# A change to a kernel

A Trainium2 kernel in Tile. Each change is traced through the code before it is run; then its result is given, and at the end why.

## The reference

~~~python
import jax, jax.numpy as jnp
from jax import lax
import numpy as np
D_MODEL = 1024
BATCH = 1
SEQ = 1024
DEPTH = 1
N_HEADS = 8
HEAD_DIM = 64
ATTN_WIDTH = N_HEADS * HEAD_DIM
IDX_HEADS = 8
IDX_DIM = 64
TOPK_MAX = 256
Q_BLOCK = 128
POOL_WINDOWS = (2, 4, 8, 16)
POOL_GROUPS = len(POOL_WINDOWS)
POOL_GROUP_DIM = 128
POOL_WIDTH = POOL_GROUPS * POOL_GROUP_DIM
D_FF = 2816
ROPE_THETA = 10000.0
EPS = 1e-6
SPLITS = (ATTN_WIDTH, HEAD_DIM, HEAD_DIM, IDX_HEADS * IDX_DIM, IDX_DIM, IDX_HEADS,
          POOL_WIDTH, D_MODEL, D_MODEL)
D_IN = sum(SPLITS)
SPLIT_POINTS = [int(c) for c in np.cumsum(SPLITS)[:-1]]
kernel_name = "hybrid_dsa_pool_macaron_block"
def rms_norm(x, g):
    xf = x.astype(jnp.float32)
    y = xf * lax.rsqrt(jnp.mean(xf * xf, axis=-1, keepdims=True) + EPS)
    return (y * g.astype(jnp.float32)).astype(x.dtype)
def rope_tables(positions, dim):
    inv_freq = ROPE_THETA ** (-jnp.arange(0, dim, 2, dtype=jnp.float32) / dim)
    ang = positions.astype(jnp.float32)[..., None] * inv_freq
    return jnp.cos(ang), jnp.sin(ang)
def apply_rope(x, cos, sin):
    xf = x.astype(jnp.float32)
    half = xf.shape[-1] // 2
    x1, x2 = xf[..., :half], xf[..., half:]
    return jnp.concatenate([x1 * cos - x2 * sin, x2 * cos + x1 * sin], axis=-1).astype(x.dtype)
def swiglu(h, w1, w3, w2):
    return (jax.nn.silu(h @ w1) * (h @ w3)) @ w2
def dsa_attention(q, k, v, qi, ki, wi, topk):
    B, S = q.shape[0], q.shape[1]
    n_blocks = S // Q_BLOCK
    scale = HEAD_DIM ** -0.5
    idx_scale = (IDX_DIM ** -0.5) * (IDX_HEADS ** -0.5)
    key_pos = jnp.arange(S)
    gather = jax.vmap(lambda t, i: t[i])
    def block(bi):
        start = bi * Q_BLOCK
        qb = lax.dynamic_slice_in_dim(q, start, Q_BLOCK, axis=1)
        qib = lax.dynamic_slice_in_dim(qi, start, Q_BLOCK, axis=1)
        wib = lax.dynamic_slice_in_dim(wi, start, Q_BLOCK, axis=1)
        qpos = start + jnp.arange(Q_BLOCK)
        causal = key_pos[None, :] <= qpos[:, None]
        dots = jnp.einsum('bqhd,bsd->bqhs', qib, ki).astype(jnp.float32)
        score = jnp.einsum('bqhs,bqh->bqs', jax.nn.relu(dots), wib.astype(jnp.float32)) * idx_scale
        score = jnp.where(causal[None], score, -jnp.inf)
        _, sel = lax.top_k(score, topk)
        valid = sel <= qpos[None, :, None]
        ks = gather(k, sel)
        vs = gather(v, sel)
        logits = jnp.einsum('bqhd,bqkd->bqhk', qb, ks).astype(jnp.float32) * scale
        logits = jnp.where(valid[:, :, None, :], logits, -jnp.inf)
        p = jax.nn.softmax(logits, axis=-1).astype(v.dtype)
        return jnp.einsum('bqhk,bqkd->bqhd', p, vs)
    out = lax.map(block, jnp.arange(n_blocks))
    return out.transpose(1, 0, 2, 3, 4).reshape(B, S, N_HEADS * HEAD_DIM)
def multiscale_pool(u, w, b, scale):
    B, S = u.shape[0], u.shape[1]
    ug = u.reshape(B, S, POOL_GROUPS, POOL_GROUP_DIM)
    count_base = jnp.arange(1, S + 1, dtype=jnp.float32)[None, :, None]
    outs = []
    for g, win in enumerate(POOL_WINDOWS):
        xg = ug[:, :, g].astype(jnp.float32)
        c = jnp.cumsum(xg, axis=1)
        lag = jnp.pad(c[:, :-win], ((0, 0), (win, 0), (0, 0)))
        mean = (c - lag) / jnp.minimum(count_base, float(win))
        outs.append(mean - xg)
    pooled = jnp.stack(outs, axis=2).astype(u.dtype)
    mixed = jnp.einsum('bsgc,gcd->bsgd', pooled, w) + b
    return mixed.reshape(B, S, POOL_WIDTH) * scale
def setup_inputs(seed: int = 0) -> dict:
    key = jax.random.key(seed)
    ks = jax.random.split(key, 24)
    L = DEPTH
    f32 = jnp.float32
    def nrm(k, shape, fan_in):
        return jax.random.normal(k, shape, f32) * (fan_in ** -0.5)
    def gain(k, shape):
        return 1.0 + 0.02 * jax.random.normal(k, shape, f32)
    return {
        "x": jax.random.normal(ks[0], (BATCH, SEQ, D_MODEL), f32),
        "positions": jnp.broadcast_to(jnp.arange(SEQ, dtype=jnp.int32), (BATCH, SEQ)),
        "ffn1_norm": gain(ks[1], (L, D_MODEL)),
        "ffn1_w1": nrm(ks[2], (L, D_MODEL, D_FF), D_MODEL),
        "ffn1_w3": nrm(ks[3], (L, D_MODEL, D_FF), D_MODEL),
        "ffn1_w2": nrm(ks[4], (L, D_FF, D_MODEL), D_FF),
        "mix_norm": gain(ks[5], (L, D_MODEL)),
        "w_in": nrm(ks[6], (L, D_MODEL, D_IN), D_MODEL),
        "q_norm": gain(ks[7], (L, HEAD_DIM)),
        "k_norm": gain(ks[8], (L, HEAD_DIM)),
        "pool_w": nrm(ks[9], (L, POOL_GROUPS, POOL_GROUP_DIM, POOL_GROUP_DIM), POOL_GROUP_DIM),
        "pool_b": 0.02 * jax.random.normal(ks[10], (L, POOL_GROUPS, POOL_GROUP_DIM), f32),
        "pool_scale": gain(ks[11], (L, POOL_WIDTH)),
        "proj_attn": nrm(ks[12], (L, ATTN_WIDTH, D_MODEL), ATTN_WIDTH),
        "proj_pool": nrm(ks[13], (L, POOL_WIDTH, D_MODEL), POOL_WIDTH),
        "w_out": nrm(ks[14], (L, D_MODEL, D_MODEL), D_MODEL),
        "ffn2_norm": gain(ks[15], (L, D_MODEL)),
        "ffn2_w1": nrm(ks[16], (L, D_MODEL, D_FF), D_MODEL),
        "ffn2_w3": nrm(ks[17], (L, D_MODEL, D_FF), D_MODEL),
        "ffn2_w2": nrm(ks[18], (L, D_FF, D_MODEL), D_FF),
    }
def reference(x, positions, ffn1_norm, ffn1_w1, ffn1_w3, ffn1_w2, mix_norm, w_in, q_norm, k_norm,
              pool_w, pool_b, pool_scale, proj_attn, proj_pool, w_out,
              ffn2_norm, ffn2_w1, ffn2_w3, ffn2_w2):
    B, S = x.shape[0], x.shape[1]
    topk = min(TOPK_MAX, S // 4)
    cos, sin = rope_tables(positions, HEAD_DIM)
    cos_h, sin_h = cos[:, :, None, :], sin[:, :, None, :]
    for l in range(DEPTH):
        x = x + 0.5 * swiglu(rms_norm(x, ffn1_norm[l]), ffn1_w1[l], ffn1_w3[l], ffn1_w2[l])
        h = rms_norm(x, mix_norm[l])
        z = h @ w_in[l]
        q, k, v, qi, ki, wi, u, g_attn, g_pool = jnp.split(z, SPLIT_POINTS, axis=-1)
        q = apply_rope(rms_norm(q.reshape(B, S, N_HEADS, HEAD_DIM), q_norm[l]), cos_h, sin_h)
        k = apply_rope(rms_norm(k, k_norm[l]), cos, sin)
        qi = apply_rope(qi.reshape(B, S, IDX_HEADS, IDX_DIM), cos_h, sin_h)
        ki = apply_rope(ki, cos, sin)
        y_attn = dsa_attention(q, k, v, qi, ki, wi, topk)
        y_pool = multiscale_pool(u, pool_w[l], pool_b[l], pool_scale[l])
        merged = (jax.nn.sigmoid(g_attn) * (y_attn @ proj_attn[l])
                  + jax.nn.sigmoid(g_pool) * (y_pool @ proj_pool[l]))
        x = x + merged @ w_out[l]
        x = x + 0.5 * swiglu(rms_norm(x, ffn2_norm[l]), ffn2_w1[l], ffn2_w3[l], ffn2_w2[l])
    return x
_drawn_inputs = setup_inputs
def setup_inputs(seed=0):
    import zlib
    import numpy as np
    out = dict(_drawn_inputs(seed))
    spreads = {}
    factors = {'ffn1_norm': 5.604,
     'mix_norm': 4.856,
     'q_norm': 8.0,
     'k_norm': 8.0,
     'pool_b': 5.43,
     'pool_scale': 6.535,
     'ffn2_norm': 7.906}
    for name, (base, spread) in spreads.items():
        noise = np.random.default_rng([zlib.crc32(name.encode()), seed]).standard_normal(out[name].shape)
        drawn = base * np.exp(spread * noise) if base else spread * noise
        out[name] = __import__('jax').numpy.asarray(drawn.astype(out[name].dtype))
    for name, factor in factors.items():
        out[name] = (out[name] * factor).astype(out[name].dtype)
    return out
~~~

## The kernel

This version passes the check below. Parts that the changes do not touch are left out, as marked.

~~~python
import concourse.bass as bass
import concourse.tile as tile
from concourse import mybir
from concourse.masks import make_identity
F32 = mybir.dt.float32
F32R = mybir.dt.float32r
I32 = mybir.dt.int32
F16 = mybir.dt.float16
AF = mybir.ActivationFunctionType
OP = mybir.AluOpType
AX = mybir.AxisListType
S = 1024
D = 1024
FF = 2816
NB = S // 128
ND = D // 128
NF = FF // 128
NPAIR = NF // 2
H = 8
HD = 64
TOPK = 256
C_Q, C_K, C_V, C_QI, C_KI, C_WI, C_U, C_GA, C_GP = 0, 512, 576, 640, 1152, 1216, 1224, 1736, 2760
WINDOWS = (2, 4, 8, 16)
EPS = 1e-6
IDX_SCALE = (64.0 ** -0.5) * (8.0 ** -0.5)
BIG = 1e30
ROUND = 12582912.0
NEWTON = -8192.0
INV_FREQ = [1.0, 0.7498942017555237, 0.5623413324356079, 0.4216965138912201, 0.3162277638912201,
            0.23713737726211548, 0.17782793939113617, 0.1333521455526352, 0.10000000149011612,
            0.0749894231557846, 0.05623413249850273, 0.04216964915394783, 0.03162277489900589,
            0.023713737726211548, 0.017782794311642647, 0.013335213996469975, 0.009999999776482582,
            0.007498942315578461, 0.005623413249850273, 0.0042169648222625256, 0.003162277629598975,
            0.0023713738191872835, 0.0017782794311642647, 0.0013335214462131262, 0.0010000000474974513,
            0.0007498941849917173, 0.000562341301701963, 0.0004216965171508491, 0.0003162277571391314,
            0.00023713737027719617, 0.00017782794020604342, 0.0001333521504420787]
TWO_PI_PIECES = []
_rest = 0x6487ED5110B4611A62633145C06E0E69
_lead = 126 - 123
for _i in range(4):
    _sh = 127 - 12 * (_i + 1)
    _q = _rest >> _sh
    TWO_PI_PIECES.append(float(_q) * 2.0 ** (_lead - 12 * (_i + 1)))
    _rest -= _q << _sh
def rr(ap):
    return ap.bitcast(F32R)
class Block:
    F_END = 71
    R_END = 136
    def __init__(self, tc, ins, out):
        self.tc, self.nc = tc, tc.nc
        self.i, self.out = ins, out
        self.pe_t = self.dv_t = 0.0
        self.bg = None
        self.nps = 0
        self.open = ()
    def cut(self, arena, end, kib, shape):
        n = 1
        for s in shape:
            n *= s
        o = int(round(kib * 256))
        assert o + n <= end * 256, (kib, shape)
        ap = arena[:, o:o + n]
        if len(shape) > 1:
            names = "abcd"[:len(shape)]
            ap = ap.rearrange(f"p ({' '.join(names)}) -> p {' '.join(names)}", **dict(zip(names, shape)))
        return ap
    def f(self, kib, *shape):
        return self.cut(self.fa, self.F_END, kib, shape)
    def r(self, kib, *shape):
        return self.cut(self.ra, self.R_END, kib, shape)
    def ps(self):
        while self.nps % 4 in self.open:
            self.nps += 1
        t = self.psum[:, self.nps % 4]
        self.nps += 1
        return t
    def mm(self, out, lhsT, rhs, start, stop):
        self.nc.tensor.matmul(out, rr(lhsT), rr(rhs), start=start, stop=stop)
        self.pe_t += max(108.0, rhs.free_size() * 0.4219)
    def tp(self, out, in_):
        self.nc.tensor.transpose(out, in_, self.ident)
        self.pe_t += 109.0
    def dve(self, n, fn, *a, **k):
        self.pump()
        self.dv_t = max(self.dv_t, self.pe_t) + 80.0 + 1.06 * n
        fn(*a, **k)
    def pump(self):
        while self.bg is not None and self.dv_t < self.pe_t:
            self.bg_step()
    def bg_step(self):
        c = next(self.bg, None)
        if c is None:
            self.bg = None
        else:
            self.dv_t += c
    def split(self, hi, lo, src, lo_on="dve"):
        nc = self.nc
        nc.scalar.copy(rr(hi), src)
        if lo_on == "dve":
            self.dve(src.free_size(), nc.vector.tensor_tensor, rr(lo), src, hi, op=OP.subtract)
        else:
            nc.gpsimd.tensor_tensor(rr(lo), src, hi, op=OP.subtract)
    def rsqrt_guess(self, y, v, t):
        V = self.nc.vector
        V.tensor_scalar(t.bitcast(I32), v.bitcast(I32), 1, None, op0=OP.logical_shift_right)
        V.tensor_scalar(y.bitcast(I32), t.bitcast(I32), -1.0, float(0x5F3759DF), op0=OP.mult, op1=OP.add)
    def rsqrt(self, y, v, t):
        V = self.nc.vector
        self.rsqrt_guess(y, v, t)
        for c in (3.0, 12.0, 768.0):
            V.tensor_tensor(t, y, y, op=OP.mult)
            V.tensor_tensor(t, t, v, op=OP.mult)
            V.scalar_tensor_tensor(y, t, c, y, op0=OP.subtract, op1=OP.mult)
        self.dv_t += 2200
    def constants(self):
# ... lines 117 to 119 left out
        self.sin = self.f(2.5, 8, 64)
        self.st = self.f(4.5, 128)
        self.cols = self.f(5.0, 128)
        self.inv = self.f(5.5, 32)
        self.cnt = self.f(5.625, 16)
        self.wi = self.f(5.6875, 64)
        self.state = self.f(70, 256)
        make_identity(nc, self.ident)
        for j, v in enumerate(INV_FREQ):
# ... lines 129 to 132 left out
    def small_inputs(self):
        nc = self.nc
        rows = self.f(66, 128)
        pos = self.f(66.5, 128)
        nc.gpsimd.memset(rows, 0.0)
        nc.scalar.dma_start(pos.bitcast(I32)[0:8, :], self.i["positions"][0].rearrange("(b p) -> b p", p=128))
        nc.scalar.dma_start(rows[32:36, :], self.i["pool_b"][0])
        nc.scalar.dma_start(rows[64:68, :], self.i["pool_scale"][0].rearrange("(g p) -> g p", p=128))
        nc.vector.tensor_copy(rows[0:8, :], pos.bitcast(I32)[0:8, :])
        t = self.ps()
        self.tp(t[:, 0, 0:128], rows)
        nc.vector.tensor_copy(self.cols, t[:, 0, 0:128])
        self.pool_b = self.cols[:, 32:36]
        self.pool_s = self.cols[:, 64:68]
    def rope_tables(self):
        nc = self.nc
        V = nc.vector
        ang, k, kh = (self.f(67 + j, 8, 32) for j in range(3))
        for b in range(NB):
            V.tensor_scalar(ang[:, b], self.inv, self.cols[:, b:b + 1], None, op0=OP.mult)
        V.tensor_scalar(k, ang, 0.15915494309189535, ROUND, op0=OP.mult, op1=OP.add)
        V.tensor_scalar(k, k, -ROUND, None, op0=OP.add)
        V.tensor_scalar(kh, k, 1.0 / 2048, ROUND, op0=OP.mult, op1=OP.add)
        V.tensor_scalar(kh, kh, -ROUND, 2048.0, op0=OP.add, op1=OP.mult)
        V.tensor_tensor(k, k, kh, op=OP.subtract)
        p = TWO_PI_PIECES
        for q, c in ((kh, p[0]), (kh, p[1]), (k, p[0]), (kh, p[2]), (k, p[1]), (kh, p[3]), (k, p[2]), (k, p[3])):
            V.scalar_tensor_tensor(ang, q, -c, ang, op0=OP.mult, op1=OP.add)
        V.tensor_scalar(ang, ang, 3.1415925, -3.1415925, op0=OP.min, op1=OP.max)
        V.scalar_tensor_tensor(k, ang, -1.0, ang, op0=OP.mult, op1=OP.max)
        V.tensor_scalar(k, k, -1.0, 1.5707963267948966, op0=OP.mult, op1=OP.add)
        A = nc.scalar
        A.activation(self.sin[:, :, 32:64], ang, AF.Sin)
        A.activation(self.cos[:, :, 0:32], k, AF.Sin)
        A.copy(self.cos[:, :, 32:64], self.cos[:, :, 0:32])
        A.mul(self.sin[:, :, 0:32], self.sin[:, :, 32:64], -1.0)
    def norm_square(self, b, hnat):
        self.nc.scalar.activation(hnat, self.X[:, b], AF.Square, accum_out=self.st[:, b:b + 1])
    def norm_stats(self, b, n):
        V = self.nc.vector
        col = lambda j: [self.st[:, 8 * j + k:8 * j + k + 1] for k in range(b, b + n)]
        ss, y, t = (self.st[:, 8 * j + b:8 * j + b + n] for j in range(3))
        self.dve(0, V.tensor_scalar, ss, ss, 1.0 / D, EPS, op0=OP.mult, op1=OP.add)
        self.rsqrt_guess(y, ss, t)
        for c in (3.0, 12.0, 768.0):
            for yy, vv, tt in zip(col(1), col(0), col(2)):
                V.scalar_tensor_tensor(tt, yy, yy, vv, op0=OP.mult, op1=OP.mult)
            for yy, tt in zip(col(1), col(2)):
                V.scalar_tensor_tensor(yy, tt, c, yy, op0=OP.subtract, op1=OP.mult)
        self.dv_t += 1800
    def norm_scale(self, b, gain, hnat, both=True):
        nc = self.nc
        x, y = self.X[:, b], self.st[:, 8 + b:9 + b]
        if both and b % 2:
            nc.scalar.activation(hnat, x, AF.Copy, scale=y)
            nc.gpsimd.tensor_tensor(hnat, hnat, gain, op=OP.mult)
        else:
            self.dve(1024, nc.vector.scalar_tensor_tensor, hnat, x, y, gain, op0=OP.mult, op1=OP.mult)
    def norm_front(self, b, gain, hnat):
        self.norm_square(b, hnat)
        self.norm_stats(b, 1)
        self.norm_scale(b, gain, hnat)
    def norm_back(self, b, hnat):
        nc = self.nc
        t = self.ps()
        tt = t.rearrange("p a (c n) -> p (a c) n", n=128)
        for c in range(ND):
            self.tp(tt[:, c], hnat[:, c * 128:(c + 1) * 128])
        hi, lo = (self.H[:, j, :, b * 128:(b + 1) * 128] for j in range(2))
        nc.scalar.copy(rr(hi), tt)
        self.dve(1024, nc.vector.tensor_tensor, rr(lo), tt, hi, op=OP.subtract)
    def gain_row(self, dst, src, queue):
        queue.dma_start(dst, src.to_broadcast([128, D]))
        self.nc.vector.tensor_scalar(dst, dst, 1.0 / NEWTON, None, op0=OP.mult)
    def wide(self, z, whi, wlo, src, n, cols=((0, 512), (512, 1024))):
        zf = z.rearrange("p a n -> p (a n)")
        for c in range(n):
            for j, (w, s) in enumerate(((whi, 0), (whi, 1), (wlo, 0))):
                for a, b in cols:
                    self.mm(zf[:, a:b], w[:, c], src(s, c)[:, a:b], start=(c == 0 and j == 0),
                            stop=(c == n - 1 and j == 2))
    def h(self, s, c):
        return self.H[:, s, c]
    def down(self, b, acts, ws, scale):
        y = self.ps()
        last = len(acts) - 1
        for k, (a, w) in enumerate(zip(acts, ws)):
            for j, (s, t) in enumerate(((0, 0), (0, 1), (1, 0))):
                for n in range(2):
                    self.mm(y[:, n], a[:, s, b * 128:(b + 1) * 128], w[:, t, n * 512:(n + 1) * 512],
                            start=(k == 0 and j == 0), stop=(k == last and j == 2))
        x = self.X[:, b]
        self.dve(1024, self.nc.vector.scalar_tensor_tensor, x, y.rearrange("p a n -> p (a n)"), scale, x, op0=OP.mult,
                 op1=OP.add)
    def ffn(self, w1, w3, w2, begin, start, hooks, last):
        nc = self.nc
# ... lines 229 to 232 left out
        at = [self.r(o, 2, 1024) for o in (112, 120, 128)]
# ... lines 234 to 237 left out
        def load13(p, j):
            if p < NPAIR:
                nc.sync.dma_start(raw[j], w13[j][:, :, p * 256:(p + 1) * 256])
        def load2(p):
            if p < NPAIR:
                nc.sync.dma_start(w2raw, w2v[:, 2 * p:2 * p + 2, :])
        def split13(u):
            if u < nu:
                p, q = divmod(u, 4)
                f, j = divmod(q, 2)
                s = spl[u % 4]
                self.split(s[:, 0], s[:, 1], raw[j][:, :, f * 128:(f + 1) * 128])
                if f == 1:
                    load13(p + 1, j)
        def split2(p):
            for f in range(2):
                self.split(w2s[f][:, 0], w2s[f][:, 1], w2raw[:, f])
            load2(p + 1)
        def finish(f, z1, z3):
            a = at[f % 3]
            nc.scalar.activation(tmp, z1.rearrange("p a n -> p (a n)"), AF.Silu)
            self.dve(1024, nc.vector.tensor_tensor, tmp, z3.rearrange("p a n -> p (a n)"), tmp, op=OP.mult)
            self.split(a[:, 0], a[:, 1], tmp)
        def pair_down(p, b):
            self.down(b, [at[(2 * p + f) % 3] for f in range(2)], w2s, 0.5)
# ... lines 263 to 269 left out
                    def quarter(z, k, q):
                        self.wide(z, spl[k][:, 0], spl[k][:, 1], self.h, ND, ((q * 256, q * 256 + 256),))
# ... lines 272 to 299 left out
        for b in range(NB):
            pair_down(NPAIR - 1, b)
            last(b)
    def rope(self, E, out, x, n, b, t1, t2):
        c = self.cos[:, b].unsqueeze(1).to_broadcast([128, n, 64])
        s0 = self.sin[:, b, 0:32].unsqueeze(1).to_broadcast([128, n, 32])
        s1 = self.sin[:, b, 32:64].unsqueeze(1).to_broadcast([128, n, 32])
        E.tensor_tensor(t1, x, c, op=OP.mult)
        E.tensor_tensor(t2[:, :, 0:32], x[:, :, 32:64], s0, op=OP.mult)
        E.tensor_tensor(t2[:, :, 32:64], x[:, :, 0:32], s1, op=OP.mult)
        E.tensor_tensor(out, t1, t2, op=OP.add)
    def narrow(self, b, parts, n, which=(0, 1)):
        t = self.ps()
        for c in range(ND):
            h = [self.H[:, s, c, b * 128:(b + 1) * 128] for s in range(2)]
            for j, (s, w) in enumerate(((0, 0), (0, 1), (1, 0))):
                for k in which:
                    self.mm(t[:, k, 0:n], h[s], parts[k][w](c), start=(c == 0 and j == 0), stop=(c == ND - 1 and j == 2))
        return t
    def ab_places(self):
        self.abraw = [self.fa[:, 38 * 256 + k * 2336:38 * 256 + (k + 1) * 2336].rearrange("p (c e) -> p c e", e=292)
                      for k in range(2)]
        o = 64 * 256
        t = [self.ra[:, o + k * 2336:o + (k + 1) * 2336].rearrange("p (c e) -> p c e", e=292) for k in range(3)]
        b0 = self.ra[:, o + 3 * 2336:o + 3 * 2336 + 1168].rearrange("p (c e) -> p c e", e=292)
        b1 = self.r(120, 4, 292)
        self.ab_tiles = (t, b0, b1)
        whole = lambda x: lambda c: x[:, c]
        self.ab = [[whole(t[0]), whole(t[1])], [whole(t[2]), lambda c: b0[:, c] if c < 4 else b1[:, c - 4]]]
    def ab_split(self, step):
        t, b0, b1 = self.ab_tiles
        nc, raw = self.nc, self.abraw
        if step == 0:
            nc.scalar.copy(rr(t[0]), raw[0])
        elif step == 1:
            nc.gpsimd.tensor_tensor(rr(t[1]), raw[0], t[0], op=OP.subtract)
        else:
            nc.scalar.copy(rr(t[2]), raw[1])
            nc.gpsimd.tensor_tensor(rr(b0), raw[1][:, 0:4], t[2][:, 0:4], op=OP.subtract)
            nc.gpsimd.tensor_tensor(rr(b1), raw[1][:, 4:8], t[2][:, 4:8], op=OP.subtract)
    def mix(self, nback):
        nc = self.nc
        A, V, P = nc.scalar, nc.vector, nc.gpsimd
        i, f, r = self.i, self.f, self.r
        winv = i["w_in"][0].rearrange("(c p) e -> p c e", p=128)
        flat = lambda t: t.rearrange("p a n -> p (a n)")
# ... lines 346 to 363 left out
        def load_pair(j):
            if j < 10:
                nc.sync.dma_start(raws[j % 2], winv[:, :, cols20[2 * j]:cols20[2 * j] + 256])
        def split_unit(u):
            if u < 20:
                k = u % 2
                s = ring[u % 3]
                self.split(s[:, 0], s[:, 1], raws[(u // 2) % 2][:, :, k * 128:(k + 1) * 128], "pool")
                if k == 1:
                    load_pair(u // 2 + 2)
        def unit(u):
            z = self.ps()
            s = ring[u % 3]
            self.wide(z, s[:, 0], s[:, 1], self.h, ND)
            return flat(z)
        def idx_cols(b):
            return self.narrow(b, self.ab, 292, which=(0, 1) if b >= 2 else (1,))
        def idx_take(b, t):
            z = zab[b % 2]
            if b >= 2:
                A.copy(z.rearrange("p (a n) -> p a n", a=2), t[:, :, 0:292])
                A.activation(self.wi[:, b * 8:b * 8 + 8], z[:, 576:584], AF.Copy, scale=IDX_SCALE)
            else:
                A.copy(z[:, 292:584], t[:, 1, 0:292])
        def idx_front(b):
            z = zab[b % 2]
            h0 = 0 if b >= 2 else 8
            n = 9 - h0
            z3 = z[:, h0 * 64:576].rearrange("p (h d) -> p h d", d=64)
            self.rope(P if b >= 2 else V, rt1[:, 0:n], z3, n, b, rt1[:, 0:n], rt2[:, 0:n])
            if b >= 2:
                A.copy(rr(qn[:, 0:8, 0]), rt1[:, 0:8])
                self.dve(512, V.tensor_tensor, qn[:, 0:8, 1], rt1[:, 0:8], qn[:, 0:8, 0], op=OP.subtract)
            kk = rt1[:, n - 1:n].to_broadcast([128, 2, 64])
            A.copy(rr(qn[:, 8]), kk)
            self.dve(128, V.tensor_tensor, qn[:, 9], kk, qn[:, 8], op=OP.subtract)
        def idx_turn(b):
            if b >= 2:
                t = self.ps().rearrange("p a (c n) -> p (a c) n", n=128)
                for h in range(8):
                    self.tp(t[:, h], flat(qn[:, h]))
                A.copy(rr(qiS[b % 2]), t)
            t = self.ps()
            for j in range(2):
                self.tp(t[:, 0, j * 128:(j + 1) * 128], flat(qn[:, 8 + j]))
            A.copy(rr(kiS[:, :, b * 128:(b + 1) * 128]), t[:, 0, 0:256].rearrange("p (a n) -> p a n", a=2))
        def idx_scores(b):
            L = (b + 1) * 128
# ... lines 412 to 426 left out
        done = set()
        junk = [Wk[:, 0:512].bitcast(F16), Wk[:, 512:1024].bitcast(F16)]
        groups = ((7, 6, 2), (5, 4, 3))
        st = self.state
        def cells(j, g):
            return st[:, 6 * j + 3 * g:6 * j + 3 * g + 3]
        def topk():
# ... lines 434 to 438 left out
            def count(g, thr, op):
                for k, b in enumerate(groups[g]):
                    V.tensor_scalar(junk[0][:, 0:n_of(b)], Ss[b], one(thr, k) if thr is not None else 0.0, None, op0=op,
                                    op1=OP.add, accum_out=one(cnt(g), k))
                    yield cost(b)
            for g in range(2):
# ... lines 445 to 449 left out
                V.tensor_scalar(flip(g).bitcast(I32), acc(g).bitcast(I32), 31, 31, op0=OP.logical_shift_left,
                                op1=OP.arith_shift_right)
            V.tensor_scalar(up(0).bitcast(I32), flip(0).bitcast(I32), -2147483648, None, op0=OP.bitwise_xor)
            yield 600
            def take(g, bit):
                if g == 0:
                    V.tensor_tensor(acc(g).bitcast(I32), cnt(g), c0, op=OP.is_ge)
                else:
                    V.tensor_scalar(acc(g).bitcast(I32), cnt(g), TOPK - 0.5, None, op0=OP.is_ge)
                V.tensor_scalar(acc(g).bitcast(I32), acc(g).bitcast(I32), bit, None, op0=OP.logical_shift_left)
                V.tensor_tensor(key(g).bitcast(I32), key(g).bitcast(I32), acc(g).bitcast(I32), op=OP.bitwise_or)
            def candidate(g, bit):
                V.tensor_scalar(cand(g).bitcast(I32), key(g).bitcast(I32), 1 << bit, None, op0=OP.bitwise_or)
                V.tensor_tensor(cand(g).bitcast(I32), cand(g).bitcast(I32), (up(0) if g == 0 else flip(1)).bitcast(I32),
                                op=OP.bitwise_xor)
            for bit in range(30, -2, -1):
# ... lines 466 to 470 left out
                for k, b in enumerate(groups[0]):
                    A.activation(junk[1][:, 0:n_of(b)], Ss[b], AF.Sign, bias=one(cand(0), k), accum_out=one(cnt(0), k))
                candidate(1, bit)
                yield 400
                yield from count(1, cand(1), OP.is_ge)
                take(1, bit)
                yield 200
            for g in range(2):
                V.tensor_tensor(val(g).bitcast(I32), key(g).bitcast(I32), flip(g).bitcast(I32), op=OP.bitwise_xor)
            yield from count(0, val(0), OP.is_gt)
            V.scalar_tensor_tensor(up(0), val(0), -1.0, val(0), op0=OP.mult, op1=OP.max)
            V.scalar_tensor_tensor(up(0), up(0), 1.2 * 2.0 ** -24, val(0), op0=OP.mult, op1=OP.add)
            V.tensor_scalar(acc(0).bitcast(I32), cnt(0), TOPK - 0.5, None, op0=OP.is_ge)
            V.copy_predicated(val(0), acc(0).bitcast(I32), up(0))
            yield 300
            for g in (0, 1):
                yield from count(g, val(g), OP.is_gt)
                V.tensor_scalar(cnt(g), cnt(g), -1.0, float(TOPK), op0=OP.mult, op1=OP.add)
            for b in range(2, NB):
                g = 0 if b in groups[0] else 1
                k = groups[g].index(b)
                n = n_of(b)
                sc, eq, cum = Ss[b], junk[0][:, 0:n], junk[1][:, 0:n]
                v = one(val(g), k)
                V.tensor_scalar(eq, sc, v, None, op0=OP.is_equal)
                yield cost(b)
                V.tensor_tensor_scan(cum, eq, eq, 0.0, op0=OP.add, op1=OP.bypass)
                yield cost(b)
                V.scalar_tensor_tensor(cum, cum, one(cnt(g), k), eq, op0=OP.is_gt, op1=OP.mult)
                yield cost(b)
                V.scalar_tensor_tensor(sc, sc, v, cum, op0=OP.is_lt, op1=OP.max)
                A.mul(sc, sc, BIG)
                done.add(b)
                yield cost(b)
        u32 = [f(54, 1024), f(58, 1024)]
        pt = [f(62, 1024), f(66, 1024)]
# ... lines 507 to 515 left out
        def window(g):
            u = u32[g % 2]
            w = WINDOWS[g]
            m, k, src = 1, 0, u
            while m < w:
                dst = pt[k % 2]
                self.dve(1024, V.tensor_tensor, dst[:, m:], src[:, m:], src[:, :S - m], op=OP.add)
                A.copy(dst[:, 0:m], src[:, 0:m])
                src, m, k = dst, 2 * m, k + 1
            dst = pt[k % 2]
            self.dve(w, V.tensor_tensor, src[:, 0:w], src[:, 0:w], self.cnt[:, 0:w], op=OP.mult)
            self.dve(1024, V.scalar_tensor_tensor, dst[:, w:], src[:, w:], 1.0 / w, u[:, w:], op0=OP.mult,
                     op1=OP.subtract)
            self.dve(w, V.tensor_tensor, dst[:, 0:w], src[:, 0:w], u[:, 0:w], op=OP.subtract)
            self.split(pooled[g % 2][:, 0], pooled[g % 2][:, 1], dst)
        def pool_out(g):
            z = self.ps()
            self.wide(z, pws[:, 0, g:g + 1], pws[:, 1, g:g + 1], lambda s, c: pooled[g % 2][:, s], 1)
            y = u32[g % 2]
            self.dve(1024, V.tensor_scalar, y, flat(z), self.pool_b[:, g:g + 1], self.pool_s[:, g:g + 1], op0=OP.add,
                     op1=OP.mult)
            self.split(ypool[g][:, 0], ypool[g][:, 1], y)
        def load_pp(j):
            if j < 4:
                nc.sync.dma_start(ppraw[j], ppv[:, :, j * 256:(j + 1) * 256])
        def gate_out(e, z, buf):
            A.activation(buf, z, AF.Sigmoid)
            nc.scalar.dma_start(self.d_gate[e], buf)
            self.pump()
        for b in range(NB):
# ... lines 546 to 548 left out
            if b == 2:
                load_pair(0)
                nc.sync.dma_start(pwraw, i["pool_w"][0].rearrange("g c d -> c g d"))
            if b >= 4:
                idx_scores(b - 2)
# ... lines 554 to 565 left out
        idx_turn(NB - 1)
        A.copy(u32[0], unit(0))
        split_unit(2)
        idx_scores(NB - 1)
        self.split(pws[:, 0], pws[:, 1], pwraw, "pool")
        window(0)
        self.bg = topk()
        def next_unit(u):
            z = unit(u)
            split_unit(u + 2)
            return z
        A.copy(u32[1], next_unit(1))
        window(1)
        load_pp(0)
        gate_out(0, next_unit(2), early)
        gate_out(1, next_unit(3), early)
        pool_out(0)
        A.copy(u32[0], next_unit(4))
        window(2)
        pool_out(1)
        A.copy(u32[1], next_unit(5))
        window(3)
        gate_out(2, next_unit(6), early)
# ... lines 589 to 592 left out
        cd = [[r(80, 8, 320), r(90, 8, 320)], [r(100, 8, 320), r(120, 8, 320)]]
        held = None
        def split_pp(e):
            if e < 8:
                pp = pps[e % 2]
                k = e % 2
                self.split(pp[:, 0], pp[:, 1], ppraw[e // 2][:, :, k * 128:k * 128 + 128], "pool")
                if e == 0 or k == 1 and e > 1:
                    load_pp(e // 2 + 1)
        split_pp(0)
        for e in range(8):
            split_pp(e + 1)
            A.activation(sg, next_unit(8 + e), AF.Sigmoid)
            if held is not None:
                nc.scalar.dma_start(self.d_pool[held], stage[held % 2])
            pp = pps[e % 2]
            z2 = self.ps()
            self.wide(z2, pp[:, 0], pp[:, 1], lambda s, c: ypool[c][:, s], 4)
            self.dve(1024, V.tensor_tensor, stage[e % 2], flat(z2), sg, op=OP.mult)
            held = e
            if e == 4:
                nc.sync.dma_start(rawCD[0], winv[:, :, 0:320])
        for e in range(4, 7):
            z = next_unit(12 + e)
# ... lines 617 to 619 left out
            gate_out(e, z, stage[e % 2])
            if e == 5:
                nc.sync.dma_start(rawCD[1], winv[:, :, 320:640])
            if e == 6:
                self.split(cd[1][0], cd[1][1], rawCD[1], "pool")
        cdp = [[(lambda x: lambda c: x[:, c])(x) for x in p] for p in cd]
        qnat = f(38, 8, 8, 64)
        kS = r(112, 2, 1024)
        vS = r(72, 8, 2, 64)
        zcd = [f(54, 640), f(56.5, 640)]
        sets = [tuple(f(o, 9, 64) for o in (59, 61.25, 63.5)), tuple(f(o, 9, 64) for o in (26.5, 28.75, 65.75))]
        khl = [f(68, 2, 2, 64), f(69, 2, 2, 64)]
        gq = f(31, 64)
        gk = f(31.25, 64)
        nc.sync.dma_start(gq, i["q_norm"].to_broadcast([128, 64]))
        nc.sync.dma_start(gk, i["k_norm"].to_broadcast([128, 64]))
        for g_ in (gq, gk):
            V.tensor_scalar(g_, g_, 1.0 / NEWTON, None, op0=OP.mult)
        def qkv_front(b, t):
            z = zcd[b % 2]
            y, t1, t2 = sets[b % 2]
            A.copy(z.rearrange("p (a n) -> p a n", a=2), t[:, :, 0:320])
            z3 = z[:, 0:576].rearrange("p (h d) -> p h d", d=64)
            A.activation(t1, z3, AF.Square)
            ss, yv, tv = (self.st[:, 72 + 9 * j:81 + 9 * j] for j in range(3))
            self.dve(576, V.tensor_reduce, ss, t1, op=OP.add, axis=AX.X)
            V.tensor_scalar(ss, ss, 1.0 / HD, EPS, op0=OP.mult, op1=OP.add)
            self.rsqrt(yv, ss, tv)
            self.dve(576, V.tensor_tensor, y, z3, yv.unsqueeze(2).to_broadcast([128, 9, 64]), op=OP.mult)
            self.dve(512, V.tensor_tensor, y[:, 0:8], y[:, 0:8], gq.unsqueeze(1).to_broadcast([128, 8, 64]), op=OP.mult)
            self.dve(64, V.tensor_tensor, y[:, 8], y[:, 8], gk, op=OP.mult)
            self.rope(V, t1, y, 9, b, t1, t2)
            self.dv_t += 2000
            A.mul(qnat[:, b], t1[:, 0:8], -0.125)
            kk = t1[:, 8:9].to_broadcast([128, 2, 64])
            kb = khl[b % 2]
            A.copy(rr(kb[:, 0]), kk)
            P.tensor_tensor(kb[:, 1], kk, kb[:, 0], op=OP.subtract)
            self.split(vS[:, b, 0], vS[:, b, 1], z[:, 576:640], "pool")
        def qkv_turn(b):
            t = self.ps()
            for j in range(2):
                self.tp(t[:, 0, j * 128:(j + 1) * 128], flat(khl[b % 2][:, j]))
            A.copy(rr(kS[:, :, b * 128:(b + 1) * 128]), t[:, 0, 0:256].rearrange("p (a n) -> p a n", a=2))
        yT = r(0, 2, 4, 1024)
        pT = [r(32, 2, 8, 2, 128), r(48, 2, 8, 2, 128)]
        lbuf = [f(o, 1024) for o in (62, 58, 54, 66)]
        qS = [r(76, 8, 128), r(80, 8, 128)]
        qhl = f(33, 8, 2, 64)
        ybuf = f(30.5, 4, 128)
        ybot = f(32.5, 128)
        pav = i["proj_attn"][0].rearrange("(c p) e -> p c e", p=128)
        paraw = [f(26.5, 4, 256), f(62, 4, 256), f(66, 4, 256), f(62, 4, 256)]
        pas = [r(o, 2, 4, 128) for o in (84, 88, 92)]
        def split_pa(e):
            if e < 8:
                p = pas[e % 3]
                k = e % 2
                self.split(p[:, 0], p[:, 1], paraw[e // 2][:, :, k * 128:k * 128 + 128], "pool")
        def q_split(b):
            self.split(qhl[:, :, 0], qhl[:, :, 1], qnat[:, b], "pool")
        def q_turn(b):
            t = self.ps().rearrange("p a (c n) -> p (a c) n", n=128)
            for h in range(8):
                self.tp(t[:, h], flat(qhl[:, h]))
            A.copy(rr(qS[b % 2]), t)
        def logits(s):
            b, h = divmod(s, 8)
            L = (b + 1) * 128
            if b >= 2 and h == 0:
                while b not in done:
                    self.bg_step()
            t = self.ps()
            for j in range(2):
                for n in range(0, L, 512):
                    w = min(512, L - n)
                    self.mm(t[:, n // 512, 0:w], qS[b % 2][:, h], kS[:, j, n:n + w], start=(j == 0), stop=(j == 1))
            p = lbuf[s % 4][:, 0:L]
            o = 100 + 4 * (s % 4)
            mx, sm = self.st[:, o:o + 1], self.st[:, o + 1:o + 2]
            bias = Ss[b] if b >= 2 else tri[:, 128 * (1 - b):256]
            self.dve(L, V.tensor_tensor_reduce, out=p, in0=flat(t)[:, 0:L], in1=bias, op0=OP.add, op1=OP.min, scale=1.0,
                     scalar=3e38, accum_out=mx)
            A.activation(p, p, AF.Exp, bias=mx, scale=-1.0, accum_out=sm)
            V.reciprocal(sm, sm)
            P.tensor_scalar(p, p, sm, 1.0, op0=OP.mult, op1=OP.mult)
        def turn(s):
            b, h = divmod(s, 8)
            p = lbuf[s % 4]
            dst = pT[(s // 2) % 2]
            t = self.ps().rearrange("p a (c n) -> p (a c) n", n=128)
            for c in range(b + 1):
                self.tp(t[:, c], p[:, c * 128:(c + 1) * 128])
            hi, lo = (dst[:, j, 0:b + 1, h % 2] for j in range(2))
            A.copy(rr(hi), t[:, 0:b + 1])
            self.dve((b + 1) * 128, V.tensor_tensor, rr(lo), t[:, 0:b + 1], hi, op=OP.subtract)
        def mixv(s):
            b, h = divmod(s, 8)
            src = pT[(s // 2) % 2]
            o = self.ps()[:, 0, 0:256]
            for c in range(b + 1):
                for j in range(2):
                    self.mm(o, flat(vS[:, c]), flat(src[:, j, c]), start=(c == 0 and j == 0), stop=(c == b and j == 1))
            hp = h // 2
            for k in range(2):
                rows = slice(64 * k, 64 * k + 64)
                A.copy(ybot[rows], o[64:128, 128 * k:128 * k + 128])
                self.dve(128, V.tensor_tensor, ybuf[rows, hp], o[0:64, 128 * k:128 * k + 128], ybot[rows], op=OP.add)
            if hp == 3:
                self.split(yT[:, 0, :, b * 128:(b + 1) * 128], yT[:, 1, :, b * 128:(b + 1) * 128], ybuf, "pool")
        steps = NB * H
        for b in range(NB):
            t = self.narrow(b, cdp, 320)
            if b > 1:
                qkv_turn(b - 2)
            if b == 4:
                q_turn(0)
            qkv_front(b, t)
            if b == 2:
                q_split(0)
            self.pump()
        qkv_turn(NB - 2)
        while self.bg is not None:
            self.bg_step()
        gate_out(7, unit(19), Wk)
        qkv_turn(NB - 1)
        nc.sync.dma_start(paraw[0], pav[:, :, 0:256])
        for s in range(steps + 6):
            if s < steps:
                if s // 8 + 1 < NB:
                    if s % 8 == 0:
                        q_split(s // 8 + 1)
                    if s % 8 == 4:
                        q_turn(s // 8 + 1)
                logits(s)
            if s >= 6 and s % 2 == 0:
                mixv(s - 5)
            if 3 <= s < steps + 3:
                turn(s - 3)
            if s in (40, 44):
                split_pa((s - 40) // 4)
        self.bg = None
        wos = [r(o, 2, 1024) for o in (96, 104)]
        mg = [r(o, 2, 1024) for o in (112, 120, 128)]
        gate = [f(38, 1024), f(42, 1024)]
        pool = [f(46, 1024), f(50, 1024)]
        woraw = f(54, 2, 1024)
        wov = i["w_out"][0].rearrange("(e p) d -> p e d", p=128)
        def load_stage(e):
            if e < 8:
                nc.sync.dma_start(gate[e % 2], self.d_gate[e])
                nc.sync.dma_start(pool[e % 2], self.d_pool[e])
        def load_pa(j):
            nc.sync.dma_start(paraw[j], pav[:, :, j * 256:(j + 1) * 256])
        load_stage(0)
        load_stage(1)
        load_pa(1)
        nc.sync.dma_start(woraw, wov[:, 0:2])
        load_pa(2)
        for b in range(NB):
            nc.sync.dma_start(self.X[:, b], self.d_x[b])
        for e in range(8):
            z = self.ps()
            self.wide(z, pas[e % 3][:, 0], pas[e % 3][:, 1], lambda s, c: yT[:, s, c], 4)
            split_pa(e + 2)
            if e == 3:
                load_pa(3)
            ga = gate[e % 2]
            self.dve(1024, V.tensor_tensor, ga, flat(z), ga, op=OP.mult)
            P.tensor_tensor(ga, ga, pool[e % 2], op=OP.add)
            self.split(mg[e % 3][:, 0], mg[e % 3][:, 1], ga)
            load_stage(e + 2)
            if e % 2 == 0:
                if e > 0:
                    for b in range(NB):
                        self.down(b, [mg[(e - 2) % 3], mg[(e - 1) % 3]], wos, 1.0)
                for k in range(2):
                    self.split(wos[k][:, 0], wos[k][:, 1], woraw[:, k])
                if e < 6:
                    nc.sync.dma_start(woraw, wov[:, e + 2:e + 4])
        return lambda b: self.down(b, [mg[6 % 3], mg[7 % 3]], wos, 1.0)
    def run(self):
        tc, nc, i = self.tc, self.nc, self.i
        with tc.tile_pool(name="arena", bufs=1) as pool, \
                tc.tile_pool(name="acc", bufs=1, space=bass.MemoryType.PSUM) as pp, \
                tc.tile_pool(name="spill", bufs=1, space=bass.MemoryType.DRAM) as dr:
            self.fa = pool.tile([128, self.F_END * 256], F32, name="fa")
            self.ra = pool.tile([128, self.R_END * 256], F32, name="ra")
            self.psum = pp.tile([128, 4, 2, 512], F32, name="psum")
            self.d_x = dr.tile([8, 128, 1024], F32, name="d_x")
            self.d_pool = dr.tile([8, 128, 1024], F32, name="d_pool")
            self.d_gate = dr.tile([8, 128, 1024], F32, name="d_gate")
# ... lines 812 to 820 left out
            def pair(b, h):
                self.norm_square(b, h[b % 3])
                self.norm_square(b + 1, h[b % 3])
                self.norm_stats(b, 2)
                self.norm_scale(b, gain, h[b % 3])
            def odd(b, h, both=True):
                self.norm_scale(b, gain, h[b % 3], both)
            def back(b, h):
                self.norm_back(b, h[b % 3])
# ... lines 830 to 847 left out
            def after_all(k, h):
                back(2 * k, h)
                back(2 * k + 1, h)
                if k == 2:
                    odd(7, h)
            def begin1(load13, split13):
                for b in range(2):
                    nc.sync.dma_start(self.X[:, b], xv[b])
                self.gain_row(gain, i["ffn1_norm"], nc.sync)
                load13(0, 0)
                for b in range(2, 4):
                    nc.sync.dma_start(self.X[:, b], xv[b])
                load13(0, 1)
                for b in range(4, 8):
                    nc.sync.dma_start(self.X[:, b], xv[b])
                self.constants()
                pair(0, hn)
# ... lines 865 to 867 left out
            def start1(q):
                back(2 * q, hn)
                back(2 * q + 1, hn)
                if q < 3:
                    odd(2 * q + 3, hn)
                if q < 2:
                    pair(2 * q + 4, hn)
            def hooks1(u, *a):
# ... lines 876 to 879 left out
                if u == 4 * NPAIR - 4:
                    nc.sync.dma_start(self.abraw[0], winv[:, :, 640:932])
                if u == 4 * NPAIR - 3:
                    self.ab_split(0)
                if u == "down" and a[0] == NPAIR - 1:
                    nc.sync.dma_start(self.abraw[1], winv[:, :, 932:1224])
                    self.gain_row(gain, i["mix_norm"], nc.scalar)
                if u == 4 * NPAIR - 2:
# ... lines 888 to 890 left out
            def last1(b):
                after_sum(b, hm)
                if b % 2:
                    for k in (b - 1, b):
                        nc.scalar.dma_start(self.d_x[k], self.X[:, k])
            self.ffn(i["ffn1_w1"][0], i["ffn1_w3"][0], i["ffn1_w2"][0], begin1, start1, hooks1, last1)
            def nback(b):
                if b in (0, 2):
                    after_all(2 + b // 2, hm)
            last_down = self.mix(nback)
            def begin2(load13, split13):
                load13(0, 0)
                load13(0, 1)
                self.gain_row(gain, i["ffn2_norm"], nc.scalar)
                for b in range(NB):
                    last_down(b)
                    if b == 0:
                        split13(0)
                    after_sum(b, hn)
            def start2(q):
                if q in (1, 3):
                    after_all(2 + q // 2, hn)
            def last2(b):
                nc.sync.dma_start(ov[b], self.X[:, b])
            self.ffn(i["ffn2_w1"][0], i["ffn2_w3"][0], i["ffn2_w2"][0], begin2, start2, lambda *a: None, last2)
_INS = ["x", "positions", "ffn1_norm", "ffn1_w1", "ffn1_w3", "ffn1_w2", "mix_norm", "w_in", "q_norm", "k_norm",
        "pool_w", "pool_b", "pool_scale", "proj_attn", "proj_pool", "w_out", "ffn2_norm", "ffn2_w1", "ffn2_w3",
        "ffn2_w2"]
def kernel(**inputs):
# ... lines 920 to 924 left out
    for name in _INS:
        a = _np.ascontiguousarray(inputs[name])
        arrays[f"in_{name}_dram"] = a
        args[name] = nc.dram_tensor(f"in_{name}_dram", a.shape, mybir.dt.from_np(a.dtype), kind="ExternalInput").ap()
    out = nc.dram_tensor("out_0_dram", (1, S, D), F32, kind="ExternalOutput").ap()
    with tile.TileContext(nc) as tc, tc.manual_schedule():
        Block(tc, args, out).run()
    r = _run(nc, [arrays], core_ids=[0])
    return r.results[0]["out_0_dram"]
~~~

## The check

Each version is built for the chip and then run in the instruction-level simulator with its race detector on. The run must end, and the outputs must be finite and agree with the reference within bounds. A version can fail by a data race, a semaphore race, a deadlock, NaN or inf, wrong values, a read of memory that it has not written, or a refusal by the build. The simulator fills memory that was never written with NaN and refuses most reads of bytes that still belong to an earlier tile. Tile gives a tile its slot at its first write; tiles of one tag take their slots in the order in which the code first writes them, while other ready work may be reordered; a deadlock over slots is found when the kernel is built.

## Change 1, to the kernel above

~~~diff
--- before.py
+++ after.py
@@ -26,6 +26,8 @@
 BIG = 1e30
 ROUND = 12582912.0
 NEWTON = -8192.0
+LAG_T = 4
+LAG_V = 6
 INV_FREQ = [1.0, 0.7498942017555237, 0.5623413324356079, 0.4216965138912201, 0.3162277638912201,
             0.23713737726211548, 0.17782793939113617, 0.1333521455526352, 0.10000000149011612,
             0.0749894231557846, 0.05623413249850273, 0.04216964915394783, 0.03162277489900589,
@@ -662,69 +664,81 @@
                 self.tp(t[:, 0, j * 128:(j + 1) * 128], flat(khl[b % 2][:, j]))
             A.copy(rr(kS[:, :, b * 128:(b + 1) * 128]), t[:, 0, 0:256].rearrange("p (a n) -> p a n", a=2))
         yT = r(0, 2, 4, 1024)
-        pT = [r(32, 2, 8, 2, 128), r(48, 2, 8, 2, 128)]
-        lbuf = [f(o, 1024) for o in (62, 58, 54, 66)]
+        pT = [r(o, 2, 8, 2, 128) for o in (32, 48, 96)]
+        lbuf = [f(o, 1024) for o in (62, 58, 54, 66, 22.5, 26.5)]
+        NL = len(lbuf)
         qS = [r(76, 8, 128), r(80, 8, 128)]
         qhl = f(33, 8, 2, 64)
         ybuf = f(30.5, 4, 128)
-        ybot = f(32.5, 128)
+        ybot = self.state[0:64]
+        banks = self.psum.rearrange("p s a n -> p (s a) n")
+        turns = [0]
         pav = i["proj_attn"][0].rearrange("(c p) e -> p c e", p=128)
-        paraw = [f(26.5, 4, 256), f(62, 4, 256), f(66, 4, 256), f(62, 4, 256)]
+        paraw = [f(6, 4, 256), f(62, 4, 256), f(66, 4, 256), f(62, 4, 256)]
         pas = [r(o, 2, 4, 128) for o in (84, 88, 92)]
         def split_pa(e):
             if e < 8:
                 p = pas[e % 3]
                 k = e % 2
                 self.split(p[:, 0], p[:, 1], paraw[e // 2][:, :, k * 128:k * 128 + 128], "pool")
+        def turn_bank():
+            turns[0] += 1
+            return banks[:, 4 + turns[0] % 3].rearrange("p (c n) -> p c n", n=128)
         def q_split(b):
             self.split(qhl[:, :, 0], qhl[:, :, 1], qnat[:, b], "pool")
-        def q_turn(b):
-            t = self.ps().rearrange("p a (c n) -> p (a c) n", n=128)
-            for h in range(8):
-                self.tp(t[:, h], flat(qhl[:, h]))
-            A.copy(rr(qS[b % 2]), t)
+        def q_turn(b, half, t):
+            for h in range(4):
+                self.tp(t[:, h], flat(qhl[:, 4 * half + h]))
+            A.copy(rr(qS[b % 2][:, 4 * half:4 * half + 4]), t)
+        def stat(s):
+            o = 100 + 4 * (s % NL)
+            return self.st[:, o:o + 1], self.st[:, o + 1:o + 2]
         def logits(s):
             b, h = divmod(s, 8)
             L = (b + 1) * 128
-            if b >= 2 and h == 0:
-                while b not in done:
-                    self.bg_step()
-            t = self.ps()
+            t = banks[:, s % 4:s % 4 + 1] if b < 4 else banks[:, 2 * (s % 2):2 * (s % 2) + 2]
             for j in range(2):
                 for n in range(0, L, 512):
                     w = min(512, L - n)
                     self.mm(t[:, n // 512, 0:w], qS[b % 2][:, h], kS[:, j, n:n + w], start=(j == 0), stop=(j == 1))
-            p = lbuf[s % 4][:, 0:L]
-            o = 100 + 4 * (s % 4)
-            mx, sm = self.st[:, o:o + 1], self.st[:, o + 1:o + 2]
+            p = lbuf[s % NL][:, 0:L]
             bias = Ss[b] if b >= 2 else tri[:, 128 * (1 - b):256]
             self.dve(L, V.tensor_tensor_reduce, out=p, in0=flat(t)[:, 0:L], in1=bias, op0=OP.add, op1=OP.min, scale=1.0,
-                     scalar=3e38, accum_out=mx)
+                     scalar=3e38, accum_out=stat(s)[0])
+        def weights(s):
+            p = lbuf[s % NL][:, 0:(s // 8 + 1) * 128]
+            mx, sm = stat(s)
             A.activation(p, p, AF.Exp, bias=mx, scale=-1.0, accum_out=sm)
+        def scaled(s):
+            p = lbuf[s % NL][:, 0:(s // 8 + 1) * 128]
+            sm = stat(s)[1]
             V.reciprocal(sm, sm)
             P.tensor_scalar(p, p, sm, 1.0, op0=OP.mult, op1=OP.mult)
         def turn(s):
             b, h = divmod(s, 8)
-            p = lbuf[s % 4]
-            dst = pT[(s // 2) % 2]
-            t = self.ps().rearrange("p a (c n) -> p (a c) n", n=128)
-            for c in range(b + 1):
-                self.tp(t[:, c], p[:, c * 128:(c + 1) * 128])
-            hi, lo = (dst[:, j, 0:b + 1, h % 2] for j in range(2))
-            A.copy(rr(hi), t[:, 0:b + 1])
-            self.dve((b + 1) * 128, V.tensor_tensor, rr(lo), t[:, 0:b + 1], hi, op=OP.subtract)
+            p = lbuf[s % NL]
+            dst = pT[(s // 2) % 3]
+            for c0 in range(0, b + 1, 4):
+                n = min(4, b + 1 - c0)
+                t = turn_bank()
+                for c in range(n):
+                    self.tp(t[:, c], p[:, (c0 + c) * 128:(c0 + c + 1) * 128])
+                hi, lo = (dst[:, j, c0:c0 + n, h % 2] for j in range(2))
+                A.copy(rr(hi), t[:, 0:n])
+                yield
+                self.dve(n * 128, V.tensor_tensor, rr(lo), t[:, 0:n], hi, op=OP.subtract)
         def mixv(s):
             b, h = divmod(s, 8)
-            src = pT[(s // 2) % 2]
-            o = self.ps()[:, 0, 0:256]
+            src = pT[(s // 2) % 3]
+            hp = h // 2
+            o = banks[:, 7, 256 * (hp % 2):256 * (hp % 2) + 256]
             for c in range(b + 1):
                 for j in range(2):
                     self.mm(o, flat(vS[:, c]), flat(src[:, j, c]), start=(c == 0 and j == 0), stop=(c == b and j == 1))
-            hp = h // 2
+            A.copy(ybot, o[64:128])
             for k in range(2):
-                rows = slice(64 * k, 64 * k + 64)
-                A.copy(ybot[rows], o[64:128, 128 * k:128 * k + 128])
-                self.dve(128, V.tensor_tensor, ybuf[rows, hp], o[0:64, 128 * k:128 * k + 128], ybot[rows], op=OP.add)
+                n = slice(128 * k, 128 * k + 128)
+                self.dve(128, V.tensor_tensor, ybuf[64 * k:64 * k + 64, hp], o[0:64, n], ybot[:, n], op=OP.add)
             if hp == 3:
                 self.split(yT[:, 0, :, b * 128:(b + 1) * 128], yT[:, 1, :, b * 128:(b + 1) * 128], ybuf, "pool")
         steps = NB * H
@@ -733,7 +747,9 @@
             if b > 1:
                 qkv_turn(b - 2)
             if b == 4:
-                q_turn(0)
+                t2 = self.ps().rearrange("p a (c n) -> p a c n", n=128)
+                for k in range(2):
+                    q_turn(0, k, t2[:, k])
             qkv_front(b, t)
             if b == 2:
                 q_split(0)
@@ -743,22 +759,28 @@
             self.bg_step()
         gate_out(7, unit(19), Wk)
         qkv_turn(NB - 1)
-        nc.sync.dma_start(paraw[0], pav[:, :, 0:256])
-        for s in range(steps + 6):
+        for s in range(steps + LAG_V + 1):
             if s < steps:
                 if s // 8 + 1 < NB:
                     if s % 8 == 0:
                         q_split(s // 8 + 1)
-                    if s % 8 == 4:
-                        q_turn(s // 8 + 1)
+                    if s % 8 in (4, 5):
+                        q_turn(s // 8 + 1, s % 8 - 4, turn_bank())
                 logits(s)
-            if s >= 6 and s % 2 == 0:
-                mixv(s - 5)
-            if 3 <= s < steps + 3:
-                turn(s - 3)
-            if s in (40, 44):
-                split_pa((s - 40) // 4)
-        self.bg = None
+            todo = turn(s - LAG_T) if LAG_T <= s < steps + LAG_T else iter(())
+            next(todo, None)
+            if s < steps:
+                weights(s)
+            if 1 <= s <= steps:
+                scaled(s - 1)
+            for _ in todo:
+                pass
+            if s >= LAG_V and (s - LAG_V) % 2:
+                mixv(s - LAG_V)
+            if s == 40:
+                nc.sync.dma_start(paraw[0], pav[:, :, 0:256])
+            if s in (48, 56):
+                split_pa((s - 48) // 8)
         wos = [r(o, 2, 1024) for o in (96, 104)]
         mg = [r(o, 2, 1024) for o in (112, 120, 128)]
         gate = [f(38, 1024), f(42, 1024)]
~~~

### Trace

1. The hunks in order.
   - `LAG_T = 4` and `LAG_V = 6` are added.
   - `pT` gains a third buffer at `r(96)`. `lbuf` gains `f(22.5)` and `f(26.5)`.
   - `ybot` becomes `self.state[0:64]`. `banks` is an eight-bank view of `psum`. `paraw[0]` moves to `f(6)`.
   - `turn_bank` rotates over banks 4, 5 and 6. `q_turn` works in halves.
   - `logits` uses banks 0 to 3 and loses its `done` wait. `weights` and `scaled` are split off, with statistics through `stat`.
   - `turn` becomes a generator over one-bank chunks. `mixv` uses halves of bank 7.
   - `q_turn(0)` is called in two halves from one `ps()`.
   - The main loop is reordered. The `paraw[0]` load goes to s=40, and the `split_pa` calls to s=48 and s=56.

2. Arena `ra`. One `pT` buffer holds 2·8·2·128 = 4096 floats, or 16 KiB: 32–48, 48–64 and 96–112. `kS` starts at 112 and runs to 120; `vS` is 72–76, `qS` is 76–84 and `pas` is 84–96. `cd` also spans 96–110, but `narrow(b, cdp, 320)` reads it only before the attention loop. The first `pT[2]` write is `turn(4)` at s=8. `wos` at 96–112 is written after the last `mixv`. The ring's place is left out, but `unit(19)` is its last use and precedes the loop. No live overlap appears.

3. Arena `fa`, new `lbuf[4]` at 22.5–26.5 and `lbuf[5]` at 26.5–30.5. `ybuf` begins at 30.5. `sets[1]` occupies 26.5–31 and 65.75–68, and its last use is `qkv_front(7)`. What sits at 22.5 is in left-out lines. The six score rows need 384+512+640+768+896+1024 = 4224 floats, which is 16.5 KiB. `wi` ends at 5.9375, so 6–22.5 would hold them exactly, and the 4 KiB `Wk` would fit 22.5–26.5. That is consistent but not printed. If `Wk` is there, its last use is the DMA of `gate_out(7, unit(19), Wk)`; the write at s=4 is an overlapping access to one tile, for which Tile emits the wait.

4. Does `paraw[0]` at 6–10 destroy scores still needed? With rows packed in ascending b, floats 0–1024 hold `Ss[2]`, `Ss[3]` and the first 128 floats of `Ss[4]`. The last `Ss[4]` read is `logits(39)`. At s=40 the loop is in b=5 and issues the DMA after `logits(40)`, so those bytes would be dead. The placement order is hidden; the chosen trip fits ascending packing. The reads are `split_pa(0)` at s=48 and `split_pa(1)` at s=56, both after the load. Later pieces use `paraw[1]` to `paraw[3]`, whose places are unchanged. The `X` reload follows both reads. Nothing printed contradicts the layout.

5. `ybot` on `state`. `state` is `f(70, 256)`, so `ybot` is [64,256] in 70–71 KiB, beyond `lbuf[3]`, which ends at 70. Its only other printed users are the `topk` cells. Has `topk` ended? `while self.bg is not None: self.bg_step()` exhausts it before the loop, so it has. The same line replaces the removed `done` wait, and by then `bg` is already `None`.

6. Operands in `mixv`. `A.copy(ybot, o[64:128])` moves 64 partitions from PSUM 64–127 to SBUF 0–63, with 256 columns on both sides. The add takes one PSUM input `o[0:64, n]`, one SBUF input `ybot[:, n]`, and writes 64 partitions at 64k. There is only one PSUM tensor, as the Trainium skill's PSUM page requires for VectorE. For k=0 and k=1 the columns 0–128 and 128–256 pair the right head's top and bottom halves.

7. Bank 7. Pairs alternate between columns 0–256 and 256–512. Does the next pair's `start` destroy the previous one? The Trainium skill's PSUM page says the first matmul clears bits over the bank but not data, and each group here finishes before the next begins on TensorE. The unread half keeps its data. A matmul beside a read of the other half would be a bank collision; Tile orders same-bank accesses of different engines within one tensor, and `banks` is a view of the one `psum` tile.

8. Logit banks. At s=31, b=3, bank 3 is written with L=512, exactly one bank. At s=32, b=4, L=640 uses banks 0–1 in widths 512 and 128; s=33 uses banks 2–3. At s=63 L=1024 uses 2–3. `flat(t)[:, 0:L]` stays in bounds. Reuse is an ordinary overlap on one tile and is waited for.

9. Generator and trips.
   - At s=0 `logits(0)` and `weights(0)` run; at s=1 `scaled(0)` follows.
   - At s=4 `turn(0)` transposes slot 0, scaled three trips earlier. At s=5 `turn(1)` runs, and at s=7 `mixv(1)` reads pair 0.
   - At s=6 `logits(6)` reuses slot 0, which `turn(0)` released at s=4.
   - At b=7, `turn(56)` makes chunks c0=0 and c0=4. The first yield leaves the low half to `for _ in todo`, which finishes both chunks with their own captured `t`, `hi` and `lo`.
   - At s=64 `scaled(63)` runs, at s=67 `turn(63)`, at s=69 `mixv(63)`. The range ends at s=70, so nothing is dropped.

10. `pT` rotation. At odd s, `turn(s-4)` completes pair (s-4)//2 while `mixv(s-6)` reads the pair before it. Different slots of three are involved. For each pair both heads and all c≤b are written before being read.

11. Statistics. Offsets are 100, 104, …, 120, and the sum's column reaches 121, inside 128. `qkv_front` uses 72–98. `mx` is written in `logits` before `weights`; `sm` is written by Exp before its reciprocal and the Pool scaling.

12. `turn_bank` and `q_turn`. Four transposes of 128 fp32 columns fill one bank. A second chunk or a `q_turn` half takes the next of 4, 5, 6. At s=4 heads 0–3 of b=1 are turned and at s=5 heads 4–7, before `logits(8)`. `qS[1]` overwrites `cd` space already read. For b=0, `t2[:, k]` is [128,4,128], matching the copy. Outputs are written through `rr`, so the rounded form reaches the matmuls.

13. Could the view `self.psum.rearrange(...)` be refused on the tile itself? Tensors are described as offering `rearrange` directly as well as after slicing; s and a are adjacent and contiguous. This leaves a small risk only.

14. Weighing: the riskiest access is `paraw[0]` over the score area, made harmless in an ascending layout by `if s == 40` coming after `logits(39)`; next is `lbuf[4]` at 22.5. Both depend on partly unprinted addresses, yet the sizes fit. No certain fault was found, so the forecast is a pass.

Verdict before the run: it passes the check (chance of passing: 86 in 100).

### Result

The version passed the check.

## Why change 1 passed

A near version gave wrong values:

~~~text
output 0 (1, 1024, 1024): relative error 8.564e-02 (under 2e-2 is asked for); farthest at (0, 614, 927): 45.82688903808594 for 22.289079666137695
~~~

From that version to this one:

~~~diff
--- before.py
+++ after.py
@@ -687,6 +687,5 @@
         def q_split(b):
             self.split(qhl[:, :, 0], qhl[:, :, 1], qnat[:, b], "pool")
-        def q_turn(b, half):
-            t = turn_bank()
+        def q_turn(b, half, t):
             for h in range(4):
                 self.tp(t[:, h], flat(qhl[:, 4 * half + h]))
@@ -749,6 +748,7 @@
                 qkv_turn(b - 2)
             if b == 4:
-                q_turn(0, 0)
-                q_turn(0, 1)
+                t2 = self.ps().rearrange("p a (c n) -> p a c n", n=128)
+                for k in range(2):
+                    q_turn(0, k, t2[:, k])
             qkv_front(b, t)
             if b == 2:
@@ -766,5 +766,5 @@
                         q_split(s // 8 + 1)
                     if s % 8 in (4, 5):
-                        q_turn(s // 8 + 1, s % 8 - 4)
+                        q_turn(s // 8 + 1, s % 8 - 4, turn_bank())
                 logits(s)
             todo = turn(s - LAG_T) if LAG_T <= s < steps + LAG_T else iter(())
~~~

The narrow loop could break most easily at b == 4. `t = self.narrow(b, cdp, 320)` stays live until `qkv_front(b, t)`, and `q_turn(0)` runs between them. `ps()` rotates over four two-bank slots, so `narrow`, `qkv_turn` and `t2 = self.ps()` get three different slots, and the transposes cannot touch `t`.

The near version instead took `t = turn_bank()` inside `q_turn`. With `turns` starting at 0, its two calls there took banks 5 and 6 whatever `ps()` had handed out. Bank 5 is the upper half of slot 2 and bank 6 the lower half of slot 3. Either slot holding `t` loses one of its two 320-column halves to transposed query data before the copy into `zcd`. Tile orders the overlapping accesses in issue order, which fits wrong values rather than a race.

The message's farthest point is row 614, and 614 // 128 = 4: block 4, the block being projected at that trip. Which slot `t` held depends on left-out allocations, so the damaged half is not shown. The deciding rule comes from the code: a fixed-bank scratch may not be used while a `ps()` result over those banks is unread. In the attention loop only the fixed `banks` view is used, so `turn_bank()` is harmless there.

On a chip. No chip run of this version is shown, and a pass in the simulator leaves that open.

The trace in hindsight. The forecast was right. Step 12 came nearest: it checked the shape of `t2[:, k]` and the half-by-half timing, but never asked whether `narrow`'s `t` was still unread, which is the risk the near version exposes. Step 8 covered bank reuse only inside the attention loop.



Steps 3 and 4 rested on a guessed ascending packing of the score rows and a guessed place for `Wk`; the passing run shows no harm from the chosen addresses on these inputs, without confirming that packing. The doubt in step 13 about `rearrange` on the tile is settled: the build accepted it.

To carry over. When a kernel mixes a rotating PSUM allocator with fixed bank indices over the same tile, check at every call site of the fixed banks which rotating results are still unread, especially in a loop before the one the fixed banks were designed for.
